# Softmax minus one-hot labels over an 8192-entry vocabulary

A Trainium2 kernel in Tile, and a series of changes to it. Each change is traced through the code, then its result is given.

The 8192 rows form 32 blocks of 256 rows, each block two rows per partition (`G = 2`), and `X` holds three blocks in `SLOTS = 3` slots. For each of 64 row steps, VectorE takes the negated maximum, ScalarE forms the exponential with its sum and scales by VectorE's reciprocal, and VectorE subtracts the one-hot by comparing an index row in PSUM with the label. `nc.sync` issues the logits loads, and `nc.scalar` the label load and the stores. All ordering is by hand inside `tc.tile_critical()`: each slot and row has a `got` semaphore for loads and a `put` semaphore for stores, rising by 16 per DMA, and each compute engine has a counter rising by 1. A load into a reused slot waits for the `put` count of the block three earlier.

## The reference

~~~python
import numpy as np
def setup_inputs():
    batch, seq_len, vocab = 8, 1024, 8192
    logits = np.random.randn(batch, seq_len, vocab).astype(np.float32)
    labels = np.random.randint(0, vocab, (batch, seq_len)).astype(np.int32)
    return {
        "logits": logits,
        "labels": labels,
    }
def reference(logits: np.ndarray, labels: np.ndarray) -> np.ndarray:
    logits_max = np.max(logits, axis=-1, keepdims=True)
    exp_logits = np.exp(logits - logits_max)
    softmax = exp_logits / np.sum(exp_logits, axis=-1, keepdims=True)
    batch, seq_len, vocab = logits.shape
    one_hot = np.zeros_like(logits)
    batch_idx = np.arange(batch)[:, None]
    seq_idx = np.arange(seq_len)[None, :]
    one_hot[batch_idx, seq_idx, labels] = 1.0
    return (softmax - one_hot).astype(np.float32)
import numpy as _np_drawn
_drawn = setup_inputs
def setup_inputs():
    _np_drawn.random.seed(115843249)
    return _drawn()
~~~

## The kernel

This version passes the check below.

~~~python
from contextlib import ExitStack
import concourse.bass as bass
import concourse.tile as tile
from concourse import mybir
from concourse._compat import with_exitstack
P = 128
G = 2
SLOTS = 3
LOADS = "r" * 32
LAST = 4
FIRST = [slice(0, 512), slice(512, 2048), slice(2048, 8192)]
@with_exitstack
def kernel_body(
    ctx: ExitStack,
    tc: tile.TileContext,
    logits: bass.AP,
    labels: bass.AP,
    out: bass.AP,
):
    nc = tc.nc
    fp32 = mybir.dt.float32
    i32 = mybir.dt.int32
    i16 = mybir.dt.int16
    Act = mybir.ActivationFunctionType
    Alu = mybir.AluOpType
    x_nv = logits.flatten_outer_dims()
    o_nv = out.flatten_outer_dims()
    N, V = x_nv.shape
    T = N // P
    B = T // G
    lab_bp = labels.rearrange("a b -> (a b)").rearrange("(b q) -> b q", q=G * P)
    x_b = x_nv.rearrange("(b p j) v -> b p j v", p=P, j=G)
    o_b = o_nv.rearrange("(b p j) v -> b p j v", p=P, j=G)
    const = ctx.enter_context(tc.tile_pool(name="const", bufs=1))
    psum = ctx.enter_context(tc.tile_pool(name="psum", bufs=1, space=bass.MemoryType.PSUM))
    X = const.tile([P, SLOTS, G, V], fp32)
    lab_raw = const.tile([B, G * P], labels.dtype)
    lab_f = const.tile([B, G, P], fp32)
    ident = const.tile([B, B], fp32)
    lab = const.tile([P, G, B], fp32)
    m, s, r = (const.tile([P, T], fp32, name=n) for n in ("m", "s", "r"))
    iota = psum.tile([P, V], i16)
    lab_ps = iota[:].bitcast(fp32)[:, :T].rearrange("p (j b) -> p j b", j=G)
    with tc.tile_critical():
        sem = tc.alloc_semaphore
        got = [[sem(f"got{i}{q}") for q in range(2)] for i in range(SLOTS)]
        put = [[sem(f"put{i}{q}") for q in range(2)] for i in range(SLOTS)]
        lab_got, dve, act, pe, pool = (sem(n) for n in ("lab_got", "dve", "act", "pe", "pool"))
        count = {}
        def run(engine, waits, counter, method, **operands):
            waits = list(dict.fromkeys(waits))
            for w in waits[:-1]:
                engine.wait_ge(*w)
            instruction = getattr(engine, method)(**operands)
            for w in waits[-1:]:
                instruction._wait_ge(*w)
            step = 16 if method == "dma_start" else 1
            instruction.then_inc(counter, step)
            count[counter.name] = count.get(counter.name, 0) + step
            return counter, count[counter.name]
        w_raw = run(nc.scalar, [], lab_got, "dma_start", out=lab_raw[:], in_=lab_bp)
        w = run(nc.gpsimd, [], pool, "memset", ap=ident[:], constant=0.0)
        w_ident = run(
            nc.gpsimd, [w], pool, "affine_select",
            out=ident[:], in_=ident[:], compare_op=Alu.not_equal, fill=1.0,
            base=0, pattern=[[-1, B]], channel_multiplier=1,
        )
        made = X[:, SLOTS - 1, G - 1, :].bitcast(i16)[:, :V]
        w_made = run(
            nc.gpsimd, [], pool, "iota", out=made, pattern=[[1, V]], base=0, channel_multiplier=0
        )
        step = mybir.dt.size(labels.dtype) // 4
        lab32 = lab_raw[:].bitcast(i32).rearrange("b (p j s) -> b j p s", j=G, s=step)
        w_lab = run(nc.vector, [w_raw], dve, "tensor_copy", out=lab_f[:], in_=lab32[:, :, :, 0])
        for j in range(G):
            w = run(
                nc.tensor, [w_ident, w_lab], pe, "transpose",
                out=lab_ps[:, j, :], in_=lab_f[:, j, :], identity=ident[:],
            )
        w_turned = run(nc.vector, [w], dve, "tensor_copy", out=lab[:], in_=lab_ps)
        w_iota = run(
            nc.vector, [w_turned, w_made], dve, "tensor_scalar",
            out=iota[:].bitcast(i32), in0=made.bitcast(i32), scalar1=0, scalar2=None, op0=Alu.bitwise_or,
        )
        every, rows = slice(0, P), slice(0, G)
        one = [slice(j, j + 1) for j in range(G)]
        halves = [slice(i, P, 2) for i in range(2)]
        PIECES = {
            "r": [(every, js) for js in one],
            "s": [(ps, js) for js in one for ps in halves],
            "t": [(ps, one[0]) for ps in halves] + [(every, js) for js in one[1:]],
            "w": [(every, rows)],
        }
        def meets(a, b):
            sets = [[set(range(*d.indices(n))) for d, n in zip(p, (P, G))] for p in (a, b)]
            return all(x & y for x, y in zip(*sets))
        loaded, stored, finished = {}, {}, []
        last_made = [((every, slice(G - 1, G)), w_iota)]
        def load(b):
            loaded[b] = []
            before = stored.get(b - SLOTS, last_made if b == SLOTS - 1 else [])
            for piece in PIECES[LOADS[b]]:
                ps, js = piece
                free = list({w[0].name: w for other, w in before if meets(piece, other)}.values())
                queue = nc.scalar if ps == halves[1] else nc.sync
                w = run(
                    queue, free, got[b % SLOTS][js.start], "dma_start",
                    out=X[ps, b % SLOTS, js, :], in_=x_b[b, ps, js, :],
                )
                loaded[b].append((piece, w))
        def store(t, done, c=slice(0, V)):
            b, j = divmod(t, G)
            piece = (every, one[j])
            w = run(
                nc.scalar, [done], put[b % SLOTS][j], "dma_start",
                out=o_b[b, :, j, c], in_=X[:, b % SLOTS, j, c],
            )
            stored.setdefault(b, []).append((piece, w))
        def row(t):
            return X[:, t // G % SLOTS, t % G, :]
        def row_max(t):
            b, j = divmod(t, G)
            arrived = {w[0].name: w for piece, w in loaded[b] if meets(piece, (every, one[j]))}
            return run(
                nc.vector, arrived.values(), dve, "tensor_reduce",
                out=m[:, t : t + 1], in_=row(t), axis=mybir.AxisListType.X, op=Alu.max, negate=True,
            )
        for b in range(SLOTS):
            load(b)
        w_max = row_max(0)
        for t in range(T):
            x = row(t)
            label = lab[:, t % G, t // G : t // G + 1]
            w = run(
                nc.scalar, [w_max], act, "activation",
                out=x, in_=x, func=Act.Exp, bias=m[:, t : t + 1], scale=1.0, accum_out=s[:, t : t + 1],
            )
            w_sum = run(nc.vector, [w], dve, "reciprocal", out=r[:, t : t + 1], in_=s[:, t : t + 1])
            if t + 1 < T:
                if (t + 1) % G == 0 and (t + 1) // G >= SLOTS:
                    load((t + 1) // G)
                w_max = row_max(t + 1)
            if t > 0:
                for c in FIRST if t == 1 else [slice(0, V)]:
                    store(t - 1, finished[t - 1], c)
            n = 1 if t + 1 < T else LAST
            cols = [slice(i * V // n, (i + 1) * V // n) for i in range(n)]
            scaled = [
                run(
                    nc.scalar, [w_sum], act, "activation",
                    out=x[:, c], in_=x[:, c], func=Act.Copy, bias=0.0, scale=r[:, t : t + 1],
                )
                for c in cols
            ]
            done = [
                run(
                    nc.vector, [w], dve, "scalar_tensor_tensor",
                    out=x[:, c], in0=iota[:, c], scalar=label, in1=x[:, c],
                    op0=Alu.is_equal, op1=Alu.subtract, reverse1=True,
                )
                for c, w in zip(cols, scaled)
            ]
            finished.append(done[-1])
        half = V // 2
        store(T - 1, done[LAST // 2 - 1], slice(0, half))
        store(T - 1, done[LAST - 1], slice(half, V))
        for b in range(B - SLOTS, B):
            last = {w[0].name: w for _, w in stored[b]}
            for w in last.values():
                nc.scalar.wait_ge(*w)
_INS = ['logits', 'labels']
_OUTS = [((8, 1024, 8192), 'float32')]
def kernel(**inputs):
    import numpy as _np
    import concourse.bacc as _bacc
    import concourse.tile as _tile
    from concourse import mybir as _mybir
    from concourse.bass_utils import run_bass_kernel_spmd as _run
    nc = _bacc.Bacc("TRN2", target_bir_lowering=False, num_devices=1)
    arrays, args = {}, []
    for name in _INS:
        a = _np.ascontiguousarray(inputs[name])
        if a.dtype.kind in "iu":
            a = a.astype(_np.int64)
        arrays[f"in_{name}_dram"] = a
        args.append(nc.dram_tensor(f"in_{name}_dram", a.shape, _mybir.dt.from_np(a.dtype), kind="ExternalInput").ap())
    for i, (shape, dtype) in enumerate(_OUTS):
        dt = _mybir.dt.from_np(_np.dtype(dtype))
        args.append(nc.dram_tensor(f"out_{i}_dram", shape, dt, kind="ExternalOutput").ap())
    with _tile.TileContext(nc) as tc:
        kernel_body(tc, *args)
    r = _run(nc, [arrays], core_ids=[0])
    got = tuple(r.results[0][f"out_{i}_dram"] for i in range(len(_OUTS)))
    return got[0]
~~~

## The check

Each version is built for the chip and then run in the instruction-level simulator with its race detector on. The run must end, and the outputs must be finite and agree with the reference within bounds. A version can fail by a data race (a PSUM bank conflict among them), a semaphore race, a deadlock, NaN or inf, wrong values, a read of memory that it has not written, or a refusal by the build. The simulator fills memory that was never written with NaN and refuses most reads of bytes that still belong to an earlier tile. Tile gives a tile its slot at its first write; tiles of one tag take their slots in the order in which the code first writes them, while other ready work may be reordered; a deadlock over slots is found when the kernel is built.

## Change 1, to the kernel above

~~~diff
--- before.py
+++ after.py
@@ -6,9 +6,8 @@
 P = 128
 G = 2
 SLOTS = 3
-LOADS = "r" * 32
+LOADS = "sst" + "r" * 29
 LAST = 4
-FIRST = [slice(0, 512), slice(512, 2048), slice(2048, 8192)]
 @with_exitstack
 def kernel_body(
     ctx: ExitStack,
@@ -101,7 +100,7 @@
             before = stored.get(b - SLOTS, last_made if b == SLOTS - 1 else [])
             for piece in PIECES[LOADS[b]]:
                 ps, js = piece
-                free = list({w[0].name: w for other, w in before if meets(piece, other)}.values())
+                free = [w for other, w in before if meets(piece, other)]
                 queue = nc.scalar if ps == halves[1] else nc.sync
                 w = run(
                     queue, free, got[b % SLOTS][js.start], "dma_start",
@@ -141,8 +140,7 @@
                     load((t + 1) // G)
                 w_max = row_max(t + 1)
             if t > 0:
-                for c in FIRST if t == 1 else [slice(0, V)]:
-                    store(t - 1, finished[t - 1], c)
+                store(t - 1, finished[t - 1])
             n = 1 if t + 1 < T else LAST
             cols = [slice(i * V // n, (i + 1) * V // n) for i in range(n)]
             scaled = [
@@ -165,8 +163,7 @@
         store(T - 1, done[LAST // 2 - 1], slice(0, half))
         store(T - 1, done[LAST - 1], slice(half, V))
         for b in range(B - SLOTS, B):
-            last = {w[0].name: w for _, w in stored[b]}
-            for w in last.values():
+            for _, w in stored[b]:
                 nc.scalar.wait_ge(*w)
 _INS = ['logits', 'labels']
 _OUTS = [((8, 1024, 8192), 'float32')]
~~~

The change splits the first three blocks' loads into pieces, some issued from `nc.scalar`, stores row 0 with one DMA, and makes `load` and the closing loop wait on every listed store. Two things are to be checked: whether `row_max` waits for all pieces counted on one `got` semaphore, and whether each closing `put` wait names a value that only the stores it stands for can produce.

For block 0 the letter `s` gives two partition halves per row. Both halves of row 0 count on `got[0][0]`, to 16 and then 32. `arrived` is keyed by semaphore name, so `row_max` keeps the pair with 32. The next DMA counted there loads block 3, and it waits for `put[0][0]`, which rises only after row 0 is finished. The load side holds.

Block 31 uses slot 1. Blocks 1, 4, up to 28 are ten stores of row 1, which leave `put[1][1]` at 160. The last row is stored by two DMAs, `slice(0, half)` recorded with 176 and `slice(half, V)` recorded with 192. Both are issued on `nc.scalar` before the closing loop, and the second does not wait for the first.

`for _, w in stored[b]:` now waits for 176 as well as 192. The Trainium skill, "DMA: Bandwidth & Descriptors", says that two DMAs in flight on one semaphore can fill each other's count. Either half can therefore satisfy 176, which is a semaphore race. A chip would lose nothing, since the wait for 192 follows.

Verdict: it fails with a semaphore race.

Result: the version failed with a semaphore race.

~~~text
SemaphoreRace: Activation (I-552) waits for semaphore $109 put11 >= 176, which can be met by Activation (I-544) (incremented it to 176) and also by Activation (I-545) (incremented it to 192): on hardware the wait may pass after either.
~~~

## Change 2, to the kernel above

~~~diff
--- before.py
+++ after.py
@@ -8,7 +8,6 @@
 SLOTS = 3
 LOADS = "r" * 32
 LAST = 4
-FIRST = [slice(0, 512), slice(512, 2048), slice(2048, 8192)]
 @with_exitstack
 def kernel_body(
     ctx: ExitStack,
@@ -101,7 +100,7 @@
             before = stored.get(b - SLOTS, last_made if b == SLOTS - 1 else [])
             for piece in PIECES[LOADS[b]]:
                 ps, js = piece
-                free = list({w[0].name: w for other, w in before if meets(piece, other)}.values())
+                free = [w for other, w in before if meets(piece, other)]
                 queue = nc.scalar if ps == halves[1] else nc.sync
                 w = run(
                     queue, free, got[b % SLOTS][js.start], "dma_start",
@@ -141,8 +140,7 @@
                     load((t + 1) // G)
                 w_max = row_max(t + 1)
             if t > 0:
-                for c in FIRST if t == 1 else [slice(0, V)]:
-                    store(t - 1, finished[t - 1], c)
+                store(t - 1, finished[t - 1])
             n = 1 if t + 1 < T else LAST
             cols = [slice(i * V // n, (i + 1) * V // n) for i in range(n)]
             scaled = [
~~~

The change stores row 0 with one DMA instead of three column ranges and lets `load` wait on every overlapping store, without keeping one wait per semaphore name. Two things are to be checked: whether each wait in `free` names a `put` value that only the store it stands for can complete, and whether `finished[0]` covers every column of `X` that the single store reads.

`store` adds 16 to `put[b % SLOTS][j]`, and row 0 now makes one such DMA. Blocks 0 to 30 therefore have exactly one entry per row in `stored[b]`. `meets` admits only the entry with the same `j`, so `free` holds one pair: 16 for block 3, 32 for block 6, and so on. The next store on that semaphore carries the row that this load brings in, so it cannot start before the wait has passed. No second DMA can supply the count. The doubled store of the last row belongs to block 31, which no load waits for, and the closing loop keeps only its total of 192 on `put[1][1]`.

At `t = 0`, `n` is 1 and `cols` is one slice over all 8192 columns. `finished[0]` is the single `scalar_tensor_tensor`, the seventh increment of `dve`. VectorE's queue is strictly first in, first out, as the Trainium skill states in "PSUM — Partial Sum Buffer". A `dve` count of 7 thus follows the write of every column that the store reads.

Verdict: it passes the check.

Result: the version passed the check.

## Change 3, to the kernel above

~~~diff
--- before.py
+++ after.py
@@ -141,8 +141,7 @@
                     load((t + 1) // G)
                 w_max = row_max(t + 1)
             if t > 0:
-                for c in FIRST if t == 1 else [slice(0, V)]:
-                    store(t - 1, finished[t - 1], c)
+                store(t - 1, finished[t - 1])
             n = 1 if t + 1 < T else LAST
             cols = [slice(i * V // n, (i + 1) * V // n) for i in range(n)]
             scaled = [
~~~

The change replaces the three column-range stores of row 0 by one store of the whole row, leaving `FIRST` defined but unused. Two things are to be checked: whether the `put[0][0]` value that the load of block 3 waits for matches the increments now made, and whether `finished[0]` follows the last write to every column that the store reads.

With one call of `store` for row 0, `put[0][0]` rises by 16, and `stored[0]` records the pair with 16 against the piece `(every, one[0])`. The load of block 3 goes through the dictionary in `free`, which keeps one pair per name, here 16 for row 0 and 16 on `put[0][1]` for row 1. The value awaited equals the whole sum issued on that semaphore. The next increment comes from the store of block 3's own row 0, which needs this load first, so 16 has one source. The recorded values come from `count`, so later blocks follow the same tally: 32 for block 6, 48 for block 9.

`cols` at `t = 0` has one slice, 0 to 8192, because `n` is 1. ScalarE's `Act.Copy` scales that slice, and the `scalar_tensor_tensor` waits for it before writing the same columns. `finished[0]` is that instruction's `dve` count of 7, and the store waits for it with its default `c=slice(0, V)`. `FIRST` is only an unread list.

Verdict: it passes the check.

Result: the version passed the check.

## Change 4, on top of change 2

~~~diff
--- before.py
+++ after.py
@@ -6,7 +6,7 @@
 P = 128
 G = 2
 SLOTS = 3
-LOADS = "r" * 32
+LOADS = "sst" + "r" * 29
 LAST = 4
 @with_exitstack
 def kernel_body(
~~~

The change loads blocks 0 and 1 as two interleaved partition halves per row and splits the first row of block 2 likewise, with the odd halves issued from `nc.scalar`. Two things are to be checked: whether `row_max` waits for the full count that both halves add to one `got` semaphore, and whether every piece of block 2 that overwrites `made` waits for `w_iota`.

Blocks 0 and 1 take `s`: for each row, partitions 0, 2, 4 and so on come by `nc.sync`, and 1, 3, 5 and so on by `nc.scalar`. Both halves add 16 to one `got` semaphore, so `loaded[0]` records 16 and 32 for row 0. Each half meets `(every, one[j])`, and `arrived` keeps the later pair per name, so `row_max` waits for 32, the full sum of the two DMAs. Block 3 adds to `got[0][0]` only after `put[0][0]` reaches 16, which follows the use of row 0. Nothing else can fill the 32.

Block 2 takes `t`: two halves of row 0, then all partitions of row 1. `made` lies in `X[:, SLOTS - 1, G - 1, :]`, slot 2 row 1, and `last_made` names `(every, slice(G - 1, G))`. The two halves have `j` 0, miss it and touch none of its bytes. The row 1 piece meets it and waits for `w_iota`, the instruction that reads `made`. From block 3 on, every piece covers all partitions and waits for the single store of the row that it overwrites.

Verdict: it passes the check.

Result: the version passed the check.

## Change 5, to the kernel above

~~~diff
--- before.py
+++ after.py
@@ -101,7 +101,7 @@
             before = stored.get(b - SLOTS, last_made if b == SLOTS - 1 else [])
             for piece in PIECES[LOADS[b]]:
                 ps, js = piece
-                free = list({w[0].name: w for other, w in before if meets(piece, other)}.values())
+                free = [w for other, w in before if meets(piece, other)]
                 queue = nc.scalar if ps == halves[1] else nc.sync
                 w = run(
                     queue, free, got[b % SLOTS][js.start], "dma_start",
~~~

The change makes `load` wait on every earlier store that overlaps the piece, where it previously kept only the last wait for each semaphore name. Two things are to be checked: whether each `put[0][0]` value awaited before block 3 is loaded can be reached only by the stores it stands for, and whether the waits for each piece cover every store still reading its part of `X`.

`FIRST` still cuts row 0 into columns 0 to 512, 512 to 2048 and 2048 to 8192. The loop at `t == 1` issues three DMAs on `nc.scalar`, each waiting only for `finished[0]`, and `stored[0]` records `put[0][0]` at 16, 32 and 48. All three carry the piece `(every, one[0])`, so all three meet block 3's first piece, and `free` now lists every pair. `run` emits `engine.wait_ge(*w)` on `nc.sync` for 16 and for 32, then attaches 48 to the load.

The three stores can be in flight together. The Trainium skill, "DMA: Bandwidth & Descriptors", says that such DMAs on one semaphore can fill each other's count. The wait for 16 can thus be met by a store other than the first, which is a semaphore race.

As for coverage, 48 is the sum of all three stores and row 1 waits for its own 16, so no reader of `X` is missed. A chip would load block 3 safely behind 48; the wait for 16 already breaks the check's rule.

Verdict: it fails with a semaphore race.

Result: the version failed with a semaphore race.

~~~text
SemaphoreRace: SP (I-127) waits for semaphore $106 put00 >= 16, which can be met by Activation (I-101) (incremented it to 16) and also by Activation (I-103) (incremented it to 48): on hardware the wait may pass after either.
~~~
